# A change to a kernel

A Trainium2 kernel in raw Bass. Each change is traced through the code before it is run; then its result is given, and at the end why.

## The inputs

From the reference program:

~~~python
D_MODEL = 2048
BATCH = 1
SEQ = 512
DEPTH = 1
DEC_BATCH = 8
DEC_SEQ = 4
PAST_LEN = 4096
PAGE_SIZE = 128
HEAD_DIM = 128
N_META = 16
H_ATT = D_MODEL // 256
H_CONV = D_MODEL // 512
H_MLSTM = D_MODEL // 512
D_ATT = H_ATT * HEAD_DIM
D_CONV = H_CONV * HEAD_DIM
D_MLSTM = H_MLSTM * HEAD_DIM
D_MIX = D_ATT + D_CONV + D_MLSTM
CONV_WIDTH = 3
D_FF = 4 * D_MODEL
Q_BLOCK = 128
CHUNK = 128
D_IN = 3 * D_ATT + 3 * D_CONV + 4 * D_MLSTM + 2 * H_MLSTM
ALPHA = (2 * DEPTH) ** 0.25
BETA_INIT = (8 * DEPTH) ** -0.25
SB_SCALE = HEAD_DIM ** -0.5
SB_BIAS_INIT = -6.0
MLSTM_K_SCALE = HEAD_DIM ** -0.5
LN_EPS = 1e-5
RMS_EPS = 1e-6
kernel_name = 'hymba_sb_conv_mlstm_step'
_drawn_inputs = setup_inputs
def setup_inputs(seed: int = 0) -> dict:
    key = jax.random.key(seed)
    ks = jax.random.split(key, 23)
    f32 = jnp.float32
    n_pages = PAST_LEN // PAGE_SIZE
    n_phys = (DEC_BATCH * n_pages * 5) // 4
    def nrm(k, shape, scale=1.0):
        return jax.random.normal(k, shape, f32) * scale
    page_table = jax.random.permutation(ks[4], n_phys)[: DEC_BATCH * n_pages]
    page_table = page_table.reshape(DEC_BATCH, n_pages).astype(jnp.int32)
    return {
        'x_prompt': nrm(ks[0], (BATCH, SEQ, D_MODEL)),
        'x_sample': nrm(ks[1], (DEC_BATCH, DEC_SEQ, D_MODEL)),
        'cache_k': nrm(ks[2], (DEPTH, n_phys, PAGE_SIZE, H_ATT, HEAD_DIM)),
        'cache_v': nrm(ks[3], (DEPTH, n_phys, PAGE_SIZE, H_ATT, HEAD_DIM)),
        'page_table': page_table,
        'state_conv': nrm(ks[5], (DEPTH, DEC_BATCH, CONV_WIDTH - 1, D_CONV)),
        'state_C': nrm(ks[6], (DEPTH, DEC_BATCH, H_MLSTM, HEAD_DIM, HEAD_DIM), 0.1),
        'state_n': nrm(ks[7], (DEPTH, DEC_BATCH, H_MLSTM, HEAD_DIM), 0.1),
        'state_m': nrm(ks[8], (DEPTH, DEC_BATCH, H_MLSTM)),
        'meta_tokens': nrm(ks[9], (N_META, D_MODEL)),
        'w_in': nrm(ks[10], (DEPTH, D_MODEL, D_IN), D_MODEL ** -0.5),
        'sb_bias': SB_BIAS_INIT + nrm(ks[22], (DEPTH, H_ATT), 0.1),
        'conv_w': nrm(ks[11], (DEPTH, CONV_WIDTH, D_CONV), CONV_WIDTH ** -0.5),
        'b_i': nrm(ks[12], (DEPTH, H_MLSTM), 0.1),
        'b_f': 3.0 + nrm(ks[13], (DEPTH, H_MLSTM), 0.5),
        'g_mix': 1.0 + nrm(ks[14], (DEPTH, D_MIX), 0.05),
        'w_out': nrm(ks[15], (DEPTH, D_MIX, D_MODEL), BETA_INIT * D_MIX ** -0.5),
        'ln1_g': 1.0 + nrm(ks[16], (DEPTH, D_MODEL), 0.05),
        'ln1_b': nrm(ks[17], (DEPTH, D_MODEL), 0.02),
        'w_up': nrm(ks[18], (DEPTH, D_MODEL, D_FF), D_MODEL ** -0.5),
        'w_down': nrm(ks[19], (DEPTH, D_FF, D_MODEL), BETA_INIT * D_FF ** -0.5),
        'ln2_g': 1.0 + nrm(ks[20], (DEPTH, D_MODEL), 0.05),
        'ln2_b': nrm(ks[21], (DEPTH, D_MODEL), 0.02),
    }
def setup_inputs(seed=0):
    import zlib
    import numpy as np
    out = dict(_drawn_inputs(seed))
    spreads = {}
    factors = {'ln1_b': 2.687, 'ln2_b': 2.772}
    for name, (base, spread) in spreads.items():
        noise = np.random.default_rng([zlib.crc32(name.encode()), seed]).standard_normal(out[name].shape)
        drawn = base * np.exp(spread * noise) if base else spread * noise
        out[name] = __import__('jax').numpy.asarray(drawn.astype(out[name].dtype))
    for name, factor in factors.items():
        out[name] = (out[name] * factor).astype(out[name].dtype)
    return out
~~~

## The kernel

This version passes the check below. Parts that the changes do not touch are left out, as marked.

~~~python
import math
from contextlib import ExitStack
import concourse.bass as bass
from concourse import mybir
F32 = mybir.dt.float32
F32R = mybir.dt.float32r
I32 = mybir.dt.int32
ALU = mybir.AluOpType
ACT = mybir.ActivationFunctionType
P = 128
D = 2048
KT = D // P
KH = KT // 2
NMETA, SEQ = 16, 512
# ... lines 15 to 21 left out
TM = T - NMETA
HALF_M = TM // 2
# ... lines 24 to 38 left out
class Chain:
    def __init__(self, eng, sem, base=0):
        self.eng, self.sem, self.base, self.n = eng, sem, base, 0
    def __call__(self, ins):
        self.n += 1
        ins.then_inc(self.sem, 1)
        self.eng.wait_ge(self.sem, self.base + self.n)
    def restart(self, base):
        self.base, self.n = base, 0
# ... lines 48 to 103 left out
def phase_project(nc, dram, keep):
    ident, qs, o_dec = (keep[x] for x in ("ident", "qs", "o_dec"))
    base = keep["base"]
    keep["prj_sems"] = []
    RAW, WH, STAGE = 3, 3, 3
    XT = 4 * NTT
    with ExitStack() as ctx:
        def sb(name, shape, dt=F32):
            return ctx.enter_context(nc.sbuf_tensor("prj_" + name, shape, dt))
        def sem(name):
            keep["prj_sems"].append(nc.alloc_semaphore("prj_" + name))
            return keep["prj_sems"][-1]
# ... lines 116 to 147 left out
        S = ps("S", [P, 2, 512])
        O, X = ps("O", [P, 512]), ps("X", [P, 512])
        BANKS = [G[:, i, :] for i in range(4)] + [S[:, 0, :], S[:, 1, :], O[:, :], X[:, :]]
        x_in = [sem(f"x_in{i}") for i in range(NTT)]
        raw_full = [sem(f"raw_full{i}") for i in range(RAW)]
        stored = [sem(f"stored{i}") for i in range(STAGE)]
        k_in = [sem(f"k_in{i}") for i in range(2)]
        v_in = [sem(f"v_in{i}") for i in range(VR)]
        (x_ps, xh_done, xl_done, scratch_out, hi_done, lo_done, unit0_done, chunk_done, evac_done, consts, small_in, pages_in,
         table_in, kt_done, q_done, qk_done, p_done, dve, a_done, aT_ps, aT_done, av_done, o_copied, oT_ps,
         o_taken, gate_in, gate_dve, gate_act, gate_ps, gate_out, att_in) = (sem(x) for x in (
# ... lines 159 to 161 left out
        v_in += [sem(f"v_last{i}") for i in range(EXTRA)]
# ... lines 163 to 169 left out
        def is_stored(eng, u):
            eng.wait_ge(stored[place(u) % STAGE], 16 * (place(u) // STAGE + 1))
        w_in = dram["w_in"][0].rearrange("(k p) n -> p k n", p=P)
        def load_w(eng, n):
            if n >= RAW:
                eng.wait_ge(lo_done, n - RAW + 1)
# ... lines 176 to 183 left out
            eng.dma_start(out, src).then_inc(raw_full[n % RAW], 16)
# ... lines 185 to 321 left out
        def _(pe):
# ... lines 323 to 349 left out
            def chunk(n):
                pe.wait_ge(lo_done, n + 1)
# ... lines 352 to 434 left out
        def _(ac):
            A = nc.scalar.activation
            def high(n):
                ac.wait_ge(raw_full[n % RAW], 16 * (n // RAW + 1))
                if n >= WH:
                    ac.wait_ge(chunk_done, n - WH + 1)
                A(wh[n % WH][:, :, :], raw[n % RAW][:, :, :], ACT.Copy).then_inc(hi_done, 1)
# ... lines 442 to 451 left out
            def evac(u):
# ... lines 453 to 456 left out
                at = half_columns(u, 0).start
# ... lines 458 to 544 left out
        def _(dv):
# ... lines 546 to 550 left out
            def low(n):
                dv.wait_ge(hi_done, n + 1)
                V.tensor_tensor(wl[n % WH][:, :, :], raw[n % RAW][:, :, :], wh[n % WH][:, :, :].bitcast(F32),
                                ALU.subtract).then_inc(lo_done, 1)
# ... lines 555 to 645 left out
def phase_mix(nc, dram, keep, rest):
# ... lines 647 to 649 left out
    with ExitStack() as ctx:
        def sb(name, shape, dt=F32):
            return ctx.enter_context(nc.sbuf_tensor("mix_" + name, shape, dt))
        def sem(name):
            return ctx.enter_context(nc.semaphore("mix_" + name))
# ... lines 655 to 715 left out
        att_in = [sem(f"att_in{i}") for i in range(2)]
        cnv_in = [sem(f"cnv_in{i}") for i in range(2)]
        c0_in = [sem(f"c0_in{i}") for i in range(2)]
        kv_out = [sem(f"kv_out{i}") for i in range(2)]
        mls_in = [sem(f"mls_in{i}") for i in range(2)]
        (small_in, state_in, consts, w_in, state_ps, state_taken, cols_taken, rows_in, kvT_done, kv_act, s_done, p_done, a_done,
# ... lines 722 to 724 left out
         norm_done, w_hi0) = (sem(x) for x in (
# ... lines 726 to 740 left out
        def _(sp):
# ... lines 742 to 770 left out
            rows = dram["gate_scratch"]
            for m in range(HM):
                sp.dma_start(m_row[:, m, :], every_partition(rows[m, 0:T], T)).then_inc(rows_in, 16)
                sp.dma_start(sbc[:, m, :], every_partition(rows[m, T:T + NS], NS)).then_inc(rows_in, 16)
# ... lines 775 to 1352 left out
def phase_out(nc, dram, keep, big):
# ... lines 1354 to 1356 left out
    with ExitStack() as ctx:
# ... lines 1358 to 1370 left out
        def sem(name):
            return ctx.enter_context(nc.semaphore("out_" + name))
# ... lines 1373 to 1384 left out
        raw_full = [sem(f"raw_full{i}") for i in range(2)]
        xr_in = [sem(f"xr_in{i}") for i in range(2)]
        (hi_done, lo_done, unit_done, y_done, consts, small_in,
         hh_done, hl_done, total_done, shift_done, c_done, c2_done, c2_ps, sd1_done,
         x1_done, acc_done, stat_done, sub_done, mul_done, bc_ps, norm_done, dve) = (sem(x) for x in (
# ... lines 1390 to 1395 left out
        def _(sp):
            w_out = dram["w_out"][0].rearrange("(k p) n -> p k n", p=P)
            w_up = dram["w_up"][0].rearrange("(k p) n -> p k n", p=P)
            def load_w(n):
                src, u = (w_out, n % KT) if n < NPASS else (w_up, n - NPASS)
                for i, ks in enumerate(HALF_K):
                    sp.wait_ge(lo_done, 2 * (n - 2) + i + 1)
                    sp.dma_start(raw[n % 2][:, ks, :], src[:, ks, u * P:(u + 1) * P]).then_inc(raw_full[n % 2], 16)
            def load_x(j):
                c, u = divmod(j, KT)
                if j >= 2:
                    sp.wait_ge(y_done, j - 1)
                at = NMETA + c * HALF_M
                sp.dma_start(xr[j % 2][:, :, :], dram["x_scratch"][:, :, u:u + 1, at:at + HALF_M].rearrange("c p a t -> p (c a) t"))\
                    .then_inc(xr_in[j % 2], 16)
            for i in range(2):
                sp.sem_inc(raw_full[i], 32)
# ... lines 1413 to 1421 left out
            for i in range(2):
                sp.wait_ge(raw_full[i], 32 * (KT + 2))
        @block.gpsimd
        def _(po):
            G_ = nc.gpsimd
            G_.memset(eps[:, 1:2], LN_EPS).then_inc(consts, 1)
            for c, cols in enumerate(HALVES):
                for n in range(KT - 1):
                    po.wait_ge(y_done, KT * c + n + 1)
# ... lines 1431 to 1439 left out
        def _(pe):
# ... lines 1441 to 1445 left out
            def unit(j):
                c = j // KT
                pe.wait_ge(lo_done, 2 * (j + 1))
                if j >= 2:
                    pe.wait_ge(y_done, j - 1)
# ... lines 1451 to 1466 left out
            def mean(c):
# ... lines 1468 to 1470 left out
                pe.wait_ge(y_done, KT * (c + 1))
# ... lines 1472 to 1477 left out
            pe.wait_ge(lo_done, 2)
# ... lines 1479 to 1495 left out
            for m in range(2):
                pe.wait_ge(lo_done, 2 * (NPASS + m + 1))
# ... lines 1498 to 1512 left out
        def _(ac):
            A = nc.scalar.activation
            def split_part(n, i):
                if i == 0:
                    ac.wait_ge(raw_full[n % 2], 32 * (n // 2 + 1))
# ... lines 1518 to 1523 left out
            def high(h, c):
                A(cell(xh, h, c), hT[:, h, HALVES[c]], ACT.Copy).then_inc(hh_done, 1)
# ... lines 1526 to 1579 left out
            ac.wait_ge(raw_full[0], 32 * (KT + 2))
# ... lines 1581 to 1583 left out
        def _(dv):
            V = nc.vector
            step = Chain(dv, dve)
            def split_part(n, i):
                dv.wait_ge(hi_done, 2 * n + i + 1)
                V.tensor_tensor(pieces_l[n % 2][i], raw[n % 2][:, HALF_K[i], :], pieces_h[n % 2][i].bitcast(F32), ALU.subtract)\
                    .then_inc(lo_done, 1)
# ... lines 1591 to 1596 left out
            def residual(j):
# ... lines 1598 to 1602 left out
                V.scalar_tensor_tensor(out, xr[j % 2][:, 1, :], ALPHA, out, ALU.mult, ALU.add).then_inc(y_done, 1)
            def from_centre(n, c):
# ... lines 1605 to 1607 left out
                dv.wait_ge(y_done, KT * c + n + 1)
# ... lines 1609 to 1638 left out
            dv.sem_inc(lo_done, 2)
# ... lines 1640 to 1696 left out
            V.tensor_tensor(ring_l[0], raw[0][:, HALF_K[0], :], ring_h[0].bitcast(F32), ALU.subtract).then_inc(lo_done, 1)
CH = 6
NBLK = DFF // (2 * P)
NUP = NBLK - 2
NCHK = NUP // CH
NPAIR = KT // 2
def phase_ff(nc, dram, keep, big):
    xh, xl, raw, ring_h, ring_l, y, G = (big[x] for x in ("xh", "xl", "raw", "ring_h", "ring_l", "y", "G"))
    ident, base, region = keep["ident"], keep["base"], big["at"]
# ... lines 1706 to 1709 left out
    BY_FREE = (0, 2, 1, 3)
# ... lines 1711 to 1714 left out
    W = HALF_M
    Q = [raw[i // 2][:, KH * (i % 2):KH * (i % 2) + KH, :] for i in range(4)]
    all_raw = keep["raw"][:, :, :, :].rearrange("p a k n -> p (a k n)")
    with ExitStack() as ctx:
        def sem(name):
            return ctx.enter_context(nc.semaphore("ff_" + name))
# ... lines 1721 to 1727 left out
        NT, WIDE = 4, 512
        def over(name, shape, at, dt=F32):
# ... lines 1730 to 1738 left out
        SUMS = ("T1", "T3", "T2", "T4")
        COMBOS = 7
        PLACE = (6, 3, 4, 2, 0, 1, 5)
        made = [base[:, KT * T - 4 * W:KT * T + 4 * W], over("made1", [P, 8 * W], U_AT)[:, :]]
        split = [[base[:, (2 * i + j) * COMBOS * W:(2 * i + j + 1) * COMBOS * W] for j in range(2)] for i in range(2)]
        SLOT = 4 * CH * W
        NSLOTS = 20
        window = over("window", [P, NSLOTS, CH, W], region, F32R)
        AHEAD = NSLOTS - 2 * COMBOS
        last_at = 2 * COMBOS * (NCHK - 1)
        spare_at, fourth_at, after_at = (region + at % NSLOTS * SLOT for at in (last_at - AHEAD, last_at, last_at + 4))
        gain, offset = (over(f"vec{i}", [P, D], spare_at + 4 * i * D)[:, :] for i in range(2))
        gain_s, offset_s, rows, out_s = (over(f"sample{i}", [P, WIDE], spare_at + 8 * D + 4 * i * WIDE)[:, :] for i in range(4))
        ident_a, select, part_sum, mv, mv_s, eps = (
            over(x, [P, n], spare_at + 8 * D + 16 * WIDE + 4 * at)[:, :]
            for x, n, at in (("ident_a", P, 0), ("select", P, P), ("part_sum", 96, 2 * P), ("mv", 8, 3 * P), ("mv_s", 8, 3 * P + 8), ("eps", 1, 3 * P + 16)))
        stats, stats_s = (over(x, [P, 4, 6], spare_at + 8 * D + 16 * WIDE + 4 * at) for x, at in (("stats", 3 * P + 32), ("stats_s", 3 * P + 64)))
        uh_end, ul_end = (over(f"u{x}_end", [P, FB, TM], spare_at + 26624 + 4 * i * FB * TM, F32R)[:, :, :] for i, x in enumerate("hl"))
        out = [over(f"out{t}", [P, D], after_at + 4 * t * D)[:, :] for t in range(NT)]
        fourth_h, fourth_l = (over(f"fourth_{i}", [P, KH, P], fourth_at + 4 * i * KH * P, F32R)[:, :, :] for i in range(2))
        X = [[G[2 * i + d // 2][:, d % 2, :] for d in range(DOWN)] for i in range(2)]
        SAMPLE = MEAN = X[1][3]
        QUARTERS = [slice(WIDE * d, WIDE * (d + 1)) for d in range(DOWN)]
        DVE_AT = {x: n + 1 for n, x in enumerate(
            ("moments s", "square s", "moments 0", "centre 0", "scale s", "gain s", "out s", "out 0", "moments 1", "centre 1",
             "out 1", "moments 2", "centre 2", "out 2", "moments 3", "centre 3.0", "centre 3.1", "centre 3.2", "centre 3.3",
             "out 3.0", "out 3.1", "out 3.2", "out 3.3"))}
        ACT_AT = {x: n + 1 for n, x in enumerate(
            ("ident_a", "select", "rows", "sd s", "sd 0", "norm s", "sd 1", "sd 2", "sd 3"))}
        PE_AT = {"rows": 1, "mean": 2, "var": 3}
        POOL_AT = {"eps": 1, "half 0": 2, "half 1": 3, "part_sum": 4}
        raw_full = [sem(f"raw_full{i}") for i in range(4)]
        five_full = [sem(f"five_full{i}") for i in range(7)]
        spilled = [sem(f"spilled{i}") for i in range(2)]
        win_in = [sem(f"win_in{i}") for i in range(COMBOS)]
        y_in = [sem(f"y_in{i}") for i in range(2)]
        (hi_done, lo_done, up_done, sum_done, copied, added, relu_done, positive, uh_done, low_done, down_ps, y_done, turned,
         sums_made, combo_hi, combo_lo, y_out, small_in, sample_ps, end_act, end_dve, end_pool, dve, stored, third_made, first_made,
         made_here) = (
            sem(x) for x in ("hi_done lo_done up_done sum_done copied added relu_done positive uh_done low_done down_ps y_done turned "
                             "sums_made combo_hi combo_lo y_out small_in sample_ps end_act end_dve end_pool dve stored third_made first_made made_here".split()))
        block = ctx.enter_context(nc.Block())
        HALVES = [slice(0, HALF_M), slice(HALF_M, TM)]
        NLOW, NSPILL = 17, 4
        FIRST_ADDS = KT
        def part(slot, kp):
            h, c = divmod(slot, 2)
            return y[:, KH * h + 2 * kp:KH * h + 2 * kp + 2, HALVES[c]]
        def pair(x, i, kp):
            return x[i][:, 2 * kp:2 * kp + 2, :]
        def first_tile(t):
            return (t + KH) % KT
        def last_raw(d):
            return flat(Q[LAST_FREE[d]]).rearrange("p (k n) -> p k n", k=FB)
        def tokens(t):
            return slice(P * t, P * (t + 1))
        def base_of(g):
            return FIRST + UP * g
        def product_at(g, n):
            return DOWN + UP * g + n + 1
        def sums_of(g):
            return 4 * g
        def five_at(g, role):
            v = g - NUP
            return (6, v) if role == 3 else (2 * role + v % 2, v // 2)
        def in_halves(g, role):
            return role in (1, 2) and (g - NUP) % 2 == 1
        def weights_of(g, role):
            return Q[role] if g < NUP else ROLE[role][(g - NUP) % 2]
        def weights_in(g, role):
            if g < NUP:
                return raw_full[role], 16 * (g + 2)
            place, times = five_at(g, role)
            return five_full[place], (32 if in_halves(g, role) else 16) * (times + 1)
        def ring(x, n, wide):
            return x[n % RING] if wide else x[n % RING][:, 0:CH, :].rearrange("p (a b) n -> p a (b n)", a=3)
# ... lines 1815 to 1818 left out
        def block_u(b, k, c):
            at = 4 + 2 * (1 - k) + c
            return made[half_of(b)][:, at * W:(at + 1) * W]
# ... lines 1822 to 1825 left out
        def sum_of(b, name):
            at = SUMS.index(name)
            return made[half_of(b)][:, at * W:(at + 1) * W]
        def combos(b):
            return made[half_of(b)][:, 0:COMBOS * W]
        def banks_of(g):
            return [G[2 * ((g + 1) % 2) + i // 2][:, i % 2, 0:W] for i in range(4)]
# ... lines 1833 to 1838 stand in the diff
            w_down = dram["w_down"][0].rearrange("(b p) n -> p b n", p=P)
            w_pairs = dram["w_down"][0].rearrange("(b h p) n -> p h b n", h=2, p=P)
            def load_up(q, b):
                sp.dma_start(Q[q], w_up[:, KH * (q % 2):KH * (q % 2) + KH, (FB * b + q // 2) * P:(FB * b + q // 2 + 1) * P])\
                    .then_inc(raw_full[q], 16)
            def load_down(q, b, t):
                sp.dma_start(flat(Q[q]).rearrange("p (k n) -> p k n", k=FB), w_down[:, FB * b:FB * (b + 1), t * P:(t + 4) * P])\
                    .then_inc(raw_full[q], 16)
            def load_role(g, role):
                if g < NUP:
                    load_up(role, block_of(g))
                    return
                chunk, p = divmod(g - NUP, NPAIR)
                k0, cols = 1 + CH * chunk, slice((2 * p + role // 2) * P, (2 * p + role // 2 + 1) * P)
                landed, to = five_full[five_at(g, role)[0]], weights_of(g, role)
                if in_halves(g, role):
                    for i in range(2):
                        sp.dma_start(to[:, :, P * i:P * (i + 1)], w_pairs[:, role % 2, k0 + i:k0 + CH:2, cols]).then_inc(landed, 16)
                else:
                    sp.dma_start(to.rearrange("p a (b n) -> p (a b) n", n=P), w_pairs[:, role % 2, k0:k0 + CH, cols]).then_inc(landed, 16)
            def spill(b):
                i = half_of(b)
                chunk, k = divmod(b - 1, CH)
                sp.wait_ge(combo_lo, b)
# ... lines 1863 to 1872 stand in the diff
                sp.dma_start(y[:, 2 * p:2 * p + 2, :], dram["y_scratch"][:, 2 * p:2 * p + 2, :]).then_inc(y_in[p % 2], 16)
# ... lines 1874 to 1930 stand in the diff
            load_role(g + 2, 1)
            for v in range(NVISIT - 1):
                g = NUP + v
                chunk, p = divmod(v, NPAIR)
                more, border = chunk < NCHK - 1, p == NPAIR - 1
                if v > 0:
                    for role, n in ((0, 4), (2, 5), (1, 6)):
                        sp.wait_ge(lo_done, base_of(g - 1) + n + 1)
                        load_role(g + 1, role)
                early = AHEAD // 2
# ... lines 1941 to 1961 stand in the diff
                if v < NPAIR - 2:
                    if v == 1:
                        sp.wait_ge(spilled[1], 16 * NUP)
                    refill_y(v + 2)
                if v == NVISIT - NPAIR + 1:
                    sp.wait_ge(up_done, product_at(NGRP - NPAIR - 1, 6))
# ... lines 1968 to 1973 left out
            for d, ready in enumerate((base_of(NGRP - 2) + 7, base_of(NGRP - 1) + 5, base_of(NGRP - 1) + 5, base_of(NGRP - 1) + 6)):
                sp.wait_ge(lo_done, ready)
# ... lines 1976 to 1988 left out
            for q in range(4):
                sp.wait_ge(raw_full[q], 16 * NBLK)
            sp.wait_ge(stored, 16 * (DOWN + NT - 1 + DOWN))
        @block.tensor
        def _(pe):
# ... lines 1994 to 1998 left out
            def up_plain():
                for n, q in enumerate(BY_FREE):
                    pe.wait_ge(lo_done, n + 1)
# ... lines 2002 to 2006 left out
                    last.then_inc(up_done, 1)
            def down_first():
                for d in range(DOWN):
                    n = DOWN + d
                    pe.wait_ge(lo_done, n + 1)
# ... lines 2012 to 2014 left out
                    for i in range(4):
                        t = 4 * d + i
                        if t >= 2:
                            pe.wait_ge(y_done, t - 1)
                        else:
                            pe.wait_ge(copied, t + 1)
                        for c, cols in enumerate(HALVES):
# ... lines 2022 to 2025 left out
            def seven(g):
                banks, wide = banks_of(g), g < NUP
                v = g - NUP
                for n, (role, x) in enumerate(PRODUCTS):
                    pe.wait_ge(lo_done, base_of(g) + n + 1)
                    if n == 0:
                        if g == 0:
                            pe.wait_ge(copied, 4)
                        elif g == 1:
                            pe.wait_ge(y_done, FIRST_ADDS)
                        elif g < NUP + 2:
                            pe.wait_ge(added, 3 * (g - 1))
                            pe.wait_ge(copied, 4 + 4 * (g - 1))
                        else:
                            pe.wait_ge(y_done, y_adds(v - 1))
                    elif wide and n in (3, 5, 6):
                        pe.wait_ge(copied, 4 + 4 * g + {3: 1, 5: 3, 6: 4}[n])
                    elif n in (3, 5, 6):
                        pe.wait_ge(y_done, y_adds(v) + {3: 1, 5: 4, 6: 5}[n])
                    if wide:
                        hi, lo, nk = HI[x], LO[x], KH
                    else:
                        chunk, p = divmod(v, NPAIR)
                        if p == 0:
                            pe.wait_ge(win_in[n], 32 * (chunk + 1))
                        at = 2 * COMBOS * chunk + 2 * n
                        hi, lo = (window[:, (at + j) % NSLOTS, :, :] for j in range(2))
                        nk = CH
                    w_hi, w_lo = (x[(base_of(g) + n) % RING] for x in (ring_h, ring_l))
                    for k in range(nk):
                        last = third(banks[BANK_OF[n]], w_hi[:, k, :], w_lo[:, k, :], hi[:, k, :], lo[:, k, :],
                                     n in OPENS and k == 0, k == nk - 1, onto=n not in OPENS)
                    last.then_inc(up_done, 1)
            def samples():
                pe.wait_ge(relu_done, NBLK)
                for d in range(DOWN):
                    pe.wait_ge(raw_full[LAST_FREE[d]], 16 * NBLK)
                pe.wait_ge(y_done, y_adds(NVISIT))
# ... lines 2064 to 2073 left out
            def down_last(base):
# ... lines 2075 to 2077 left out
                for t in range(NT):
                    if t >= 2:
                        pe.wait_ge(end_dve, DVE_AT[f"centre {t - 2}"])
                    for d in range(DOWN):
                        if t == 0:
                            pe.wait_ge(lo_done, base + d + 1)
# ... lines 2084 to 2094 left out
                        if t == 0 and d == 2:
                            pe.wait_ge(end_act, ACT_AT["rows"])
# ... lines 2097 to 2108 left out
        def _(ac):
            A = nc.scalar.activation
            def high(n, src, wide=True):
                if n >= FIRST + RING:
                    ac.wait_ge(up_done, n - FIRST - RING + DOWN + 1)
                elif n >= DOWN + RING:
                    ac.wait_ge(down_ps, 4 * (n - DOWN - RING + 1))
                elif n >= RING:
                    ac.wait_ge(up_done, n - RING + 1)
                A(ring(ring_h, n, wide), src, ACT.Copy).then_inc(hi_done, 1)
            def take(m, out):
                A(two(out), G[m][:, :, 0:HALF_M], ACT.Copy).then_inc(copied, 1)
            def turn_high(x, kp, made, times):
                ac.wait_ge(made, times)
                A(pair(HI, x, kp), pair(WHOLE, x, kp), ACT.Copy).then_inc(turned, 1)
# ... lines 2124 to 2126 left out
            for n in range(1, 3):
                high(n, Q[BY_FREE[n]])
            ac.wait_ge(relu_done, 1)
            A(uh[:, :, :], u2, ACT.Copy).then_inc(uh_done, 1)
            for kp in range(4):
                turn_high(T3, kp, third_made, kp + 1)
                turn_high(T2, kp, made_here, 2 * kp + 1)
                turn_high(T4, kp, made_here, 2 * kp + 2)
                n = 3 + kp
                if n >= 4:
                    ac.wait_ge(raw_full[BY_FREE[n % 4]], 16)
                high(n, Q[BY_FREE[n % 4]])
            ac.wait_ge(up_done, DOWN)
# ... lines 2140 to 2149 stand in the diff
                else:
                    ac.wait_ge(sum_done, sums_of(g) + {3: 2, 4: 3, 5: 1, 6: 4}[n])
                high(base_of(g) + n, weights_of(g, PRODUCTS[n][0]), g < NUP)
            def copy(out, bank, g, n):
                ac.wait_ge(up_done, product_at(g, n))
                A(out, bank, ACT.Copy).then_inc(copied, 1)
            def next_high(g, n):
                if g + 1 < NGRP:
                    high_of(g + 1, n)
                else:
                    ac.wait_ge(raw_full[LAST_FREE[n]], 16 * NBLK)
                    ac.wait_ge(lo_done, base_of(NGRP - 1) + 7)
                    high(base_of(NGRP) + n, Q[LAST_FREE[n]])
# ... lines 2163 to 2167 left out
            def combos_high(b):
                i = half_of(b)
                ac.wait_ge(sums_made, 4 * b)
                if b <= 2:
                    ac.wait_ge(y_out, 16 * NSPILL)
                else:
                    ac.wait_ge(spilled[i], 32 * ((b - 1) // 2))
# ... lines 2175 to 2195 left out
            for v in range(NVISIT):
# ... lines 2197 to 2201 left out
                if v == NVISIT - NPAIR + 1:
                    ac.wait_ge(up_done, product_at(NGRP - NPAIR - 1, 6))
# ... lines 2204 to 2208 left out
            ac.wait_ge(raw_full[LAST_FREE[3]], 16 * NBLK)
            A(fourth_h, Q[LAST_FREE[3]], ACT.Copy).then_inc(hi_done, 1)
# ... lines 2211 to 2215 left out
            ac.wait_ge(sample_ps, PE_AT["rows"])
            A(rows, SAMPLE, ACT.Copy).then_inc(end_act, 1)
# ... lines 2218 to 2225 left out
            A(out_s, rows, ACT.Identity, scale=mv_s[:, 4:5], bias=mv_s[:, 5:6]).then_inc(end_act, 1)
            for t in range(1, NT):
                deviation(t)
        @block.vector
        def _(dv):
            V = nc.vector
            def low(n, src, wide=True):
                dv.wait_ge(hi_done, n + 1)
                V.tensor_tensor(ring(ring_l, n, wide), src, ring(ring_h, n, wide).bitcast(F32), ALU.subtract).then_inc(lo_done, 1)
            def relu_square(x):
                V.scalar_tensor_tensor(x, x, 0.0, x, ALU.max, ALU.mult).then_inc(relu_done, 1)
            def add_first(t):
                dv.wait_ge(down_ps, t + 1)
                out = two(y[:, first_tile(t), :])
                V.scalar_tensor_tensor(out, G[t % 2][:, :, 0:HALF_M], 1.0 / ALPHA, out, ALU.mult, ALU.add).then_inc(y_done, 1)
            def combine(out, in0, in1, op):
                V.tensor_tensor(out, in0, in1, op).then_inc(sum_done, 1)
            def accumulate(out, in1):
                V.tensor_tensor(out, out, in1, ALU.add).then_inc(added, 1)
            def make(x, in0, in1, op, kp):
                V.tensor_tensor(pair(WHOLE, x, kp), in0, in1, op).then_inc(made_here, 1)
            def turn_low(x, kp, n):
                dv.wait_ge(turned, n)
                V.tensor_tensor(pair(LO, x, kp), pair(WHOLE, x, kp), pair(HI, x, kp).bitcast(F32), ALU.subtract).then_inc(low_done, 1)
            def first_low(kp):
                turn_low(T1, kp, 13 + kp)
            def low_of(g, n):
                low(base_of(g) + n, weights_of(g, PRODUCTS[n][0]), g < NUP)
            def next_low(g, n):
                if g + 1 < NGRP:
                    low_of(g + 1, n)
                else:
                    low(base_of(NGRP) + n, Q[LAST_FREE[n]])
# ... lines 2259 to 2262 left out
            def third_sum(g):
                dv.wait_ge(sum_done, sums_of(g) + 1)
                dv.wait_ge(lo_done, base_of(g) + 2)
# ... lines 2266 to 2271 left out
            dv.sem_inc(lo_done, 1)
            dv.wait_ge(copied, 2)
            relu_square(u2)
            low(1, Q[BY_FREE[1]])
            dv.wait_ge(uh_done, 1)
            V.tensor_tensor(ul[:, :, :], u2, uh[:, :, :].bitcast(F32), ALU.subtract).then_inc(low_done, 1)
            low(2, Q[BY_FREE[2]])
            for kp in range(4):
                third, second = (pair(WHOLE, x, kp) for x in (T3, T2))
                dv.wait_ge(third_made, kp + 1)
                make(T2, third, part(0, kp), ALU.add, kp)
                dv.wait_ge(made_here, 2 * kp + 1)
                make(T4, part(2, kp), second, ALU.subtract, kp)
                turn_low(T3, kp, 3 * kp + 1)
                dv.wait_ge(made_here, 2 * kp + 2)
# ... lines 2287 to 2305 stand in the diff
            def last_add(g):
                dv.wait_ge(up_done, product_at(g, 6))
                dv.wait_ge(copied, 4 + 4 * g + 3)
                accumulate(block_u(block_of(g), 0, 1), banks_of(g)[2])
            second_sum(0)
            for g in range(NUP):
# ... lines 2312 to 2320 left out
                dv.wait_ge(up_done, product_at(g, 2))
# ... lines 2322 to 2328 left out
                dv.wait_ge(up_done, product_at(g, 5))
# ... lines 2330 to 2334 left out
            def to_y(out, src):
                V.scalar_tensor_tensor(out, src, 1.0 / ALPHA, out, ALU.mult, ALU.add).then_inc(y_done, 1)
            def last_to_y(g):
                v = g - NUP
                dv.wait_ge(up_done, product_at(g, 6))
                dv.wait_ge(y_done, y_adds(v) + 4)
                to_y(y[:, 2 * (v % NPAIR), HALVES[1]], banks_of(g)[2])
            for v in range(NVISIT):
# ... lines 2343 to 2351 left out
                dv.wait_ge(up_done, product_at(g, 0))
# ... lines 2353 to 2356 left out
                dv.wait_ge(up_done, product_at(g, 1))
                to_y(y[:, right, HALVES[0]], banks[3])
                low_of(g, 4)
                dv.wait_ge(up_done, product_at(g, 2))
                dv.wait_ge(y_done, y_adds(v) + 1)
                to_y(y[:, left, HALVES[0]], banks[1])
                low_of(g, 5)
                dv.wait_ge(up_done, product_at(g, 3))
                to_y(y[:, left, HALVES[1]], banks[0])
                low_of(g, 6)
                dv.wait_ge(up_done, product_at(g, 4))
# ... lines 2368 to 2373 left out
                dv.wait_ge(up_done, product_at(g, 5))
                dv.wait_ge(y_done, y_adds(v) + 5)
# ... lines 2376 to 2381 left out
            V.tensor_tensor(fourth_l, Q[LAST_FREE[3]], fourth_h.bitcast(F32), ALU.subtract).then_inc(lo_done, 1)
# ... lines 2383 to 2409 left out
            dv.wait_ge(end_act, ACT_AT["rows"])
# ... lines 2411 to 2438 left out
            for d, cols in enumerate(QUARTERS):
# ... lines 2440 to 2442 left out
            for d, cols in enumerate(QUARTERS):
# ... lines 2444 to 2446 left out
        def _(po):
# ... lines 2448 to 2450 left out
            for kp in range(4):
                G_.tensor_tensor(pair(WHOLE, T3, kp), part(3, kp), part(1, kp), ALU.subtract).then_inc(third_made, 1)
            po.wait_ge(up_done, DOWN)
            for kp in range(4):
                G_.tensor_tensor(pair(WHOLE, T1, kp), part(1, kp), part(0, kp), ALU.subtract).then_inc(first_made, 1)
            for b in range(1, NUP + 1):
                po.wait_ge(relu_done, b + 1)
                if b == 1:
                    po.wait_ge(y_out, 16 * NSPILL)
                elif b > 2:
                    po.wait_ge(combo_lo, b - 2)
                made_sum(sum_of(b, "T3"), block_u(b, 1, 1), block_u(b, 0, 1), ALU.subtract)
                made_sum(sum_of(b, "T1"), block_u(b, 0, 1), block_u(b, 0, 0), ALU.subtract)
                po.wait_ge(sums_made, 4 * b - 3)
# ... lines 2465 to 2470 stand in the diff
                G_.tensor_tensor(part_sum[:, NS * i:NS * (i + 1)], ident[:, 2 * NS * i:2 * NS * i + NS], ident[:, 2 * NS * i + NS:2 * NS * (i + 1)],
                                 ALU.add).then_inc(end_pool, 1)
            po.wait_ge(end_pool, POOL_AT["half 1"])
            G_.tensor_tensor(part_sum[:, 2 * NS:3 * NS], part_sum[:, 0:NS], part_sum[:, NS:2 * NS], ALU.add).then_inc(end_pool, 1)
def phase_mlp(nc, dram, keep):
    with ExitStack() as ctx:
# ... lines 2477 to 2479 left out
        for n, name in (("ring_h", "wh"), ("ring_l", "wl")):
            two_slots, third = keep[name + "0"], ctx.enter_context(nc.sbuf_tensor(f"big_{name}2", [P, KH, P], F32R))
            big[n] = [two_slots[:, 0:KH, :], two_slots[:, KH:KT, :], third[:, :, :]]
        big["at"] = -(-nc.sbuf_base // 32) * 32
        for n, j in (("h", 0), ("l", 1)):
            tiles = [nc.alloc_sbuf_tensor_at(f"big_x{n}{i}", [P, KH, HALF_M], F32R, offset=big["at"] + (at + j) * COMBO)[:, :, :]
                     for i, at in enumerate(COMBO_AT)]
# ... lines 2487 to 2502 left out
        base = sb("base", [P, KT * T + 2 * TM])
# ... lines 2504 to 2527 left out
def kernel(**inputs):
# ... lines 2529 to 2532 left out
    arrays, dram = {}, {}
# ... lines 2534 to 2536 left out
        dram[name] = nc.dram_tensor("in_" + name, a.shape, mybir.dt.from_np(a.dtype), kind="ExternalInput").ap()
    for name, shape in _OUTS:
        dram[name] = nc.dram_tensor("out_" + name, shape, F32, kind="ExternalOutput").ap()
    dram["x_scratch"] = nc.dram_tensor("x_scratch", (2, P, KT, T), F32, kind="Internal").ap()
    dram["prj_scratch"] = nc.dram_tensor("prj_scratch", (NUNIT, P, T), F32, kind="Internal").ap()
    dram["gate_scratch"] = nc.dram_tensor("gate_scratch", (HM, T + NS), F32, kind="Internal").ap()
    dram["y_scratch"] = nc.dram_tensor("y_scratch", (P, KT, TM), F32, kind="Internal").ap()
    dram["u_scratch"] = nc.dram_tensor("u_scratch", (NCHK, 2, 7, P, CH, HALF_M), F32, kind="Internal").ap()
# ... lines 2545 to 2547 left out
~~~

## The check

Each version is built for the chip and then run in the instruction-level simulator with its race detector on. The run must end, and the outputs must be finite and agree with the reference within bounds. A version can fail by a data race, a semaphore race, a deadlock, NaN or inf, wrong values, a read of memory that it has not written, or a refusal by the build. The simulator fills memory that was never written with NaN and refuses most reads of bytes that still belong to an earlier tile.

## Change 1, to the kernel above

~~~diff
--- before.py
+++ after.py
@@ -1833,6 +1833,10 @@
         def y_adds(v):
             return FIRST_ADDS + 7 * v
         u2_end = made[half_of(LAST_BLK)][:, 4 * W:8 * W].rearrange("p (a n) -> p a n", a=FB)
+        def fill_window(eng, chunk, n, j):
+            at = 2 * COMBOS * chunk + 2 * n + j
+            eng.dma_start(window[:, at % NSLOTS, :, :].bitcast(F32), dram["u_scratch"][chunk, j, PLACE[n]])\
+                .then_inc(win_in[n], 16)
         @block.sync
         def _(sp):
             w_up = dram["w_up"][0].rearrange("(k p) n -> p k n", p=P)
@@ -1863,10 +1867,6 @@
                 for j in range(2):
                     sp.dma_start(dram["u_scratch"][chunk, j, :, :, k, :].rearrange("c p t -> p c t"),
                                  split[i][j].rearrange("p (c t) -> p c t", c=COMBOS)).then_inc(spilled[i], 16)
-            def fill_window(chunk, n, j):
-                at = 2 * COMBOS * chunk + 2 * n + j
-                sp.dma_start(window[:, at % NSLOTS, :, :].bitcast(F32), dram["u_scratch"][chunk, j, PLACE[n]])\
-                    .then_inc(win_in[n], 16)
             def refill_y(p):
                 if p >= 2:
                     sp.wait_ge(y_done, y_adds(p - 2) + 1)
@@ -1874,57 +1874,36 @@
             for d in range(DOWN):
                 sp.wait_ge(lo_done, d + 1)
                 load_down(BY_FREE[d], 0, first_tile(4 * d))
+            def spill_y(i):
+                rows = slice(KT // NSPILL * i, KT // NSPILL * (i + 1))
+                sp.dma_start(dram["y_scratch"][:, rows, :], y[:, rows, :]).then_inc(y_out, 16)
             for d in range(DOWN):
                 sp.wait_ge(lo_done, DOWN + d + 1)
                 load_role(0, BY_FREE[d])
-            def spill_y(i):
-                rows = slice(KT // NSPILL * i, KT // NSPILL * (i + 1))
-                sp.dma_start(dram["y_scratch"][:, rows, :], y[:, rows, :]).then_inc(y_out, 16)
-            sp.wait_ge(y_done, FIRST_ADDS)
-            spill_y(3)
+            for i in range(NSPILL):
+                sp.wait_ge(y_done, KT // NSPILL * (i + 1))
+                spill_y(first_tile(KT // NSPILL * i) // (KT // NSPILL))
             for g in range(NUP - 1):
                 sp.wait_ge(lo_done, base_of(g) + 5)
                 load_role(g + 1, 0)
-                if g == 0:
-                    spill_y(0)
                 sp.wait_ge(sum_done, sums_of(g) + 4)
                 load_role(g + 1, 3)
-                if g == 0:
-                    spill_y(1)
                 sp.wait_ge(lo_done, base_of(g) + 6)
                 load_role(g + 1, 2)
-                if g == 0:
-                    spill_y(2)
                 sp.wait_ge(lo_done, base_of(g) + 7)
                 load_role(g + 1, 1)
                 spill(g + 1)
             g = NUP - 1
-            def fill_first(product, places):
-                sp.wait_ge(up_done, product_at(g, product))
-                for at in places:
-                    fill_window(0, at // 2, at % 2)
-            for i in range(2):
-                sp.wait_ge(spilled[i], 32 * (CH // 2))
-            fill_first(0, (0, 1))
             sp.wait_ge(sum_done, sums_of(g) + 4)
             load_role(g + 1, 3)
-            fill_first(1, (2, 3))
-            sp.wait_ge(lo_done, base_of(g) + 5)
-            load_role(g + 1, 0)
-            fill_first(1, (4,))
-            fill_first(2, (5,))
-            sp.wait_ge(lo_done, base_of(g) + 6)
-            load_role(g + 1, 2)
-            fill_first(2, (6, 7))
+            for role, n in ((0, 4), (2, 5)):
+                sp.wait_ge(lo_done, base_of(g) + n + 1)
+                load_role(g + 1, role)
             sp.wait_ge(y_out, 16 * NSPILL)
             sp.wait_ge(spilled[0], 16 * NUP)
             refill_y(0)
             sp.wait_ge(lo_done, base_of(g) + 7)
             load_role(g + 1, 1)
-            fill_first(3, (8, 9))
-            fill_first(4, (10, 11))
-            fill_first(4, (12,))
-            fill_first(5, (13,))
             sp.wait_ge(up_done, product_at(g, 6))
             load_role(g + 2, 0)
             load_role(g + 2, 2)
@@ -1941,21 +1920,21 @@
                 if more and border:
                     sp.wait_ge(up_done, product_at(g, 0))
                     for j in range(2):
-                        fill_window(chunk + 1, early, j)
+                        fill_window(sp, chunk + 1, early, j)
                 sp.wait_ge(sum_done, sums_of(g) + 4)
                 load_role(g + 1, 3)
                 if more and border:
                     for n in range(early + 1, COMBOS):
                         sp.wait_ge(up_done, product_at(g, n - early))
                         for j in range(2):
-                            fill_window(chunk + 1, n, j)
+                            fill_window(sp, chunk + 1, n, j)
                 elif more and 3 <= p < 3 + early:
                     if p == 3:
                         for i in range(2):
                             sp.wait_ge(spilled[i], 32 * (CH // 2) * (chunk + 2))
                         sp.wait_ge(up_done, product_at(g - 4, 6))
                     for j in range(2):
-                        fill_window(chunk + 1, p - 3, j)
+                        fill_window(sp, chunk + 1, p - 3, j)
                 if v == 0:
                     refill_y(1)
                     spill(NUP)
@@ -2140,10 +2119,10 @@
             ac.wait_ge(low_done, 1)
             for m in range(2):
                 take(2 + m, u2[:, 1 - m, :])
+            ac.wait_ge(raw_full[BY_FREE[3]], 16)
+            high(7, Q[BY_FREE[3]])
             for kp in range(4):
                 turn_high(T1, kp, first_made, kp + 1)
-            ac.wait_ge(raw_full[BY_FREE[3]], 16)
-            high(7, Q[BY_FREE[3]])
             def high_of(g, n):
                 if n in (0, 1, 2):
                     ac.wait_ge(*weights_in(g, PRODUCTS[n][0]))
@@ -2287,19 +2266,19 @@
                 turn_low(T2, kp, 3 * kp + 2)
                 turn_low(T4, kp, 3 * kp + 3)
                 low(3 + kp, Q[BY_FREE[(3 + kp) % 4]])
-            for t in range(3):
+            for t in range(5):
                 add_first(t)
-            for kp in range(4):
-                first_low(kp)
-                add_first(3 + kp)
             low(7, Q[BY_FREE[3]])
-            add_first(7)
+            for t in (5, 6):
+                add_first(t)
             dv.wait_ge(copied, 4)
             relu_square(u2)
-            add_first(8)
+            for t in (7, 8):
+                add_first(t)
             low_of(0, 0)
-            for t in (9, 10, 11, 12):
-                add_first(t)
+            for kp in range(4):
+                add_first(9 + kp)
+                first_low(kp)
             low_of(0, 1)
             for t in (13, 14, 15):
                 add_first(t)
@@ -2465,6 +2444,12 @@
                 made_sum(sum_of(b, "T2"), sum_of(b, "T3"), block_u(b, 0, 0), ALU.add)
                 po.wait_ge(sums_made, 4 * b - 1)
                 made_sum(sum_of(b, "T4"), block_u(b, 1, 0), sum_of(b, "T2"), ALU.subtract)
+            for i in range(2):
+                po.wait_ge(spilled[i], 32 * (CH // 2))
+            for product, places in enumerate(((0, 1), (2, 3, 4), (5, 6, 7), (8, 9), (10, 11, 12), (13,))):
+                po.wait_ge(up_done, product_at(NUP - 1, product))
+                for at in places:
+                    fill_window(po, 0, at // 2, at % 2)
             po.wait_ge(up_done, product_at(NGRP - NPAIR - 1, 6))
             G_.memset(eps, LN_EPS).then_inc(end_pool, 1)
             for i in range(2):
~~~

### Trace

1. The diff, hunk by hunk.
 - `fill_window` moves to block scope and takes `eng`. It touches `window`, `u_scratch` and `win_in`.
 - SP: `spill_y` now runs four times, gated by `y_done` 4, 8, 12, 16. `fill_first` disappears. `load_role` keeps its waits at group NUP-1.
 - SP, later chunks: the same fills, with `sp` passed in.
 - ACT: `high(7)` moves in front of the four `turn_high(T1, ...)`.
 - DVE: the `add_first` and `first_low` calls are reordered. This touches `y`, `down_ps`, `turned`, `y_done` and `low_done`.
 - Pool: after the sums loop it waits for `spilled` and `up_done`, then issues the 14 fills of chunk 0.

2. Spill rows. `first_tile(t)` is `(t + KH) % KT`, with KH 8 and KT 16. For i=0, `first_tile(0)` is 8 and 8//4 is 2, so rows 8..11 are spilled after `y_done` reaches 4. Adds 0..3 wrote tiles 8..11. For i=1 it is tile 12, rows 12..15, after 8. For i=2 it is tile 0, rows 0..3, after 12. For i=3 it is rows 4..7 after 16. Each row group is complete when it is read. `y_out` still reaches 64, the value that `16 * NSPILL` asks for. These reads are ordered.

3. Could the SP waits starve the weight loads? The four `load_role(0, ...)` calls come before the `y_done` waits. Group 0 therefore has its weights without any spill. `load_role(1, 0)` follows `y_done` 16, which depends only on the down products and on weights already loaded. There is no cycle there.

4. Can the reordered DVE list stall? `high(7)` takes the branch `n >= DOWN + RING` (ring of 3) and needs `down_ps` 4. DVE runs adds 0..4 first, and PE's t=4 needs `lo_done` 6, which the loop ending in low(6) has supplied. `low(7)` then runs, and adds 5 and 6 follow. Add 8 needs `down_ps` 9. PE's t=8 has d=2, which needs `lo_done` 7 and `y_done` 7, both available. `high(8)` needs `down_ps` 8, which is reached. `high(9)` needs `down_ps` 12; t=11 needs `y_done` 10, given by add 9. `first_low(kp)` waits for `turned` 13+kp, which ACT supplies before `high(8)`. Add 12 needs d=3 and `lo_done` 8, given by low(7). No cycle shows.

5. Who reads `y` while the adds write it? Pool runs `po.wait_ge(up_done, DOWN)` and then, for kp=0..3, `G_.tensor_tensor(pair(WHOLE, T1, kp), part(1, kp), part(0, kp), ALU.subtract).then_inc(first_made, 1)`. `part(slot, kp)` with slots 0 and 1 has h=0, so it is `y[:, 2*kp:2*kp+2, ...]`. kp=0 reads tiles 0 and 1 in both halves, and kp=3 reads tiles 6 and 7. These must be the values from before the down product is added. Add t writes `first_tile(t)`: adds 0..7 write tiles 8..15, which is safe against T1. Add 8 writes tile 0, add 9 tile 1, add 15 tile 7.

6. How was add 8 ordered before? `first_low(kp)` calls `turn_low(T1, kp, 13 + kp)`, which waits for `turned` 13..16. Those increments come from ACT after `ac.wait_ge(made, times)` on `first_made` 1..4. All four came before `add_first(8)`, so every Pool read had finished. `low(7)` carried the same order, because `high(7)` stood behind the four T1 turns.

7. How is it ordered now? The DVE order is adds 0..4, low(7), adds 5 and 6, `copied` 4, `relu_square`, adds 7 and 8, `low_of(0, 0)`, then `add_first(9 + kp)` with `first_low(kp)`. The question is whether anything before add 8 implies `first_made` >= 1.
 - low(7) waits for `hi_done` 8. `high(7)` is now issued ahead of the T1 turns, so it carries nothing from `first_made`.
 - `copied` 4 comes from `take(2 + m, ...)`, also ahead of the turns.
 - `down_ps` 9 comes from PE t=8, whose printed waits are `lo_done` 7 and `y_done` 7. Both go back to DVE and ACT work ahead of the turns.
 - SP loads hang on `lo_done` only.
 - Earlier Pool results reach the others through `third_made`, which covers T3 and not T1.
 Lines 2012 to 2014 in `down_first` are left out. A wait there for a T1 entry of `low_done` would stop this version, since no T1 low is made before add 9.

8. Adds 9 to 15 are covered. `low_of(0, 0)` waits for `hi_done` 9. Taking group 0's first high as issued after the T1 turns, that implies `first_made` 4, because ACT is a strict FIFO. Only add 8 lies outside. Its write of `y[:, 0, :]` by DVE and the Pool read of tiles 0 and 1 for kp=0 are on different engines with no semaphore path. Both become possible after `up_done` 4. The Trainium skill's architecture page says that engines run in parallel and synchronise only through semaphores.

9. Would values also go wrong? On a usual schedule Pool begins its T1 read just after `up_done` 4, while add 8 comes after many matmuls, so the numbers probably stay right. The ordering is missing all the same.

10. Pool fills. Waits for `spilled` at 96 cover blocks 1, 3, 5 and 2, 4, 6. `combos_high` serialises successive spills of one half, so no mixed count satisfies them. Places 0..13 follow the products that release them: product 0 frees 0, 1; product 1 frees 2..4; product 2 frees 5..7; product 3 frees 8, 9; product 4 frees 10..12; product 5 frees 13. These are the old pairs. Each `win_in[n]` gets 32. The F32 bitcast of `window` makes a plain copy, legal from GpSimd. Chunk 1's first SP fill takes slots 14 and 15, disjoint from these.

11. Could the fills deadlock? They sit behind `relu_done` NUP+1 for b=NUP. PE's first visit needs `win_in[0]`, so the relu of block NUP must not wait for that visit. The ACT lines that issue it are left out. Nothing printed closes a cycle.

12. Weighing. The spills, the fills and the stall checks hold on the printed lines. The lost edge from Pool's `first_made` 1 to `add_first(8)` on tile 0 is certain in the wait graph and is met early in the phase. The forecast is a data race on `y`, reported before any value differs. The residual doubt is a wait hidden in the left-out PE lines.

Verdict before the run: it fails with a data race (chance of passing: 17 in 100).

### Result

The version failed with a data race.

~~~text
RaceCondition: Single-core race (core 0)
WRITE(base) without proper synchronization with prior op READ(base) which is Pool instruction #239, but this WRITE is only synchronized with Pool instructions through #238.
Prior Instruction I-37974 :  PL TensorTensor wait:S[ff_up_done]>=4 out=[dt.float32@ff_whole1_20738_set:[[2176, 128], [1, 544]]] in=[dt.float32@base_set+288:[[10048, 128], [560, 2], [1, 272]], dt.float32@base_set+16:[[10048, 128], [560, 2], [1, 272]]] op=AluOpType.subtract  update:S[ff_first_made]++1
Current Instruction I-35278 : DVE TensorScalarPtr wait:S[ff_down_ps]>=9 out=[dt.float32@base_set+16:[[10048, 128], [1, 544]]] in=[dt.float32@big_G0_set:[[1024, 128], [512, 2], [1, 272]], 0.8408964152537146, dt.float32@base_set+16:[[10048, 128], [1, 544]]] op0=AluOpType.mult reverse0=False op1=AluOpType.add reverse1=False apply_transpose=False is_tensor_scalar_addr=False is_scalar_tensor_tensor=True is_tensor_tensor_scan=False negate_second_output=False  update:S[ff_y_done]++1
~~~

## Trying a fix

Steps 7 and 8 found this: Pool #239 is the kp=0 T1 subtraction reading `base`, and the DVE write waiting for `ff_down_ps` 9 is `add_first(8)`. It needs `first_made` 1; adds 9 to 15 already follow `hi_done` 9, behind the T1 turns.

~~~diff
--- before.py
+++ after.py
@@ -2274,6 +2274,7 @@
             dv.wait_ge(copied, 4)
             relu_square(u2)
-            for t in (7, 8):
-                add_first(t)
+            add_first(7)
+            dv.wait_ge(first_made, 1)
+            add_first(8)
             low_of(0, 0)
             for kp in range(4):
~~~

The wait puts the Pool read of tiles 0 and 1 before the write of tile 0. Pool needs only `up_done` 4 for it, so no cycle arises, and its later increments of `first_made` follow the counted one. The open risk is a hidden fault: `low(7)` no longer implies the T1 lows, which now precede only `low_of(0, 1)`, and the product order is left out. The Pool fills are also untested. A pass is more likely than not. Chance of passing: 77 in 100.

The patched version stopped with an error in the simulator.

~~~text
RuntimeError: Attempt to update semaphore #139 ff_win_in0 but it's being used by a software dma
~~~

### A second try, on top of the first

The race on `base` is no longer reported, so another fault it hid shows. The message says semaphore #139, `ff_win_in0`, was to be updated while it is used by a software DMA. In `fill_window`, `.then_inc(win_in[n], 16)` serves every chunk. The added line `fill_window(po, 0, at // 2, at % 2)` makes chunk 0 a Pool DMA, the software kind, whereas `fill_window(sp, chunk + 1, p - 3, j)` later increments `win_in[0]` from SP, the hardware kind. All seven `win_in` share the slip. A repair can keep the two kinds on separate semaphores. Seven `first_in` for chunk 0 leave its fills on Pool; PE then waits for `first_in[n]` 32 in chunk 0, and for `win_in[n]` 32 * chunk afterwards.

~~~diff
--- before.py
+++ after.py
@@ -1772,4 +1772,5 @@
         spilled = [sem(f"spilled{i}") for i in range(2)]
         win_in = [sem(f"win_in{i}") for i in range(COMBOS)]
+        first_in = [sem(f"first_in{i}") for i in range(COMBOS)]
         y_in = [sem(f"y_in{i}") for i in range(2)]
         (hi_done, lo_done, up_done, sum_done, copied, added, relu_done, positive, uh_done, low_done, down_ps, y_done, turned,
@@ -1837,5 +1838,5 @@
             at = 2 * COMBOS * chunk + 2 * n + j
             eng.dma_start(window[:, at % NSLOTS, :, :].bitcast(F32), dram["u_scratch"][chunk, j, PLACE[n]])\
-                .then_inc(win_in[n], 16)
+                .then_inc(win_in[n] if chunk else first_in[n], 16)
         @block.sync
         def _(sp):
@@ -2027,5 +2028,5 @@
                         chunk, p = divmod(v, NPAIR)
                         if p == 0:
-                            pe.wait_ge(win_in[n], 32 * (chunk + 1))
+                            pe.wait_ge(*((win_in[n], 32 * chunk) if chunk else (first_in[n], 32)))
                         at = 2 * COMBOS * chunk + 2 * n
                         hi, lo = (window[:, (at + j) % NSLOTS, :, :] for j in range(2))
~~~

Each semaphore now has one kind of DMA. Two fills per product give 32 on both sets, and chunk 1 starts `win_in` from zero, so the waits match. The risks are seven more semaphores against the limit, a left-out line that counts on `win_in`, and a later race that the stop hid. Number 139 suggests room, and every printed use is changed, so a pass is likely. Chance of passing: 80 in 100.

The patched version passed the check.

The run confirms both cures under this check: `add_first(8)` follows Pool's read, and no `win_in` has two kinds of DMA. The patched version was not run on a chip. Only the overlap of add 8 with the first T1 read is given up; the new order and the Pool fills stay. No hunk was tested alone, and the room for seven more semaphores, inferred from number 139, is borne out only by the build.

## Why change 1 failed

The rule for the race comes from the first message and from the Trainium skill's architecture page: engines are ordered only by semaphores, and unsynchronised access to one memory is a real hazard. In the passing kernel `first_low(kp)`, with its waits for `turned` 13 to 16, stood before add 8, and `low(7)` carried the same order. A chip could therefore give T1 some updated values if Pool lags; whether it does is not run.

The second fault has its own rule, from the second message: in this simulator a semaphore may not be incremented from elsewhere while it is being used by a software DMA. Before the change every printed fill was issued from SP, so each `win_in[n]` had one kind of DMA. The counts alone do not show a race: SP's first chunk 1 fill stands behind `lo_done` waits for visit 2, and by then PE has passed its `win_in[n]` waits for chunk 0, which are in visit 0. The message reports a rule about who may update the semaphore; whether a chip would give wrong results with the shared one is not shown. The Trainium skill's page on DMA likewise advises one dedicated semaphore for a DMA.

The trace in hindsight. Steps 5 to 7 decided the reported race: add 8 writes tile 0, Pool's kp=0 reads it, and no wait before add 8 reaches `first_made`.

Step 8 rested on an assumed place of group 0's first high, step 11 on left-out ACT lines, and step 9's "probably stay right" is a guess about timing. Step 3's "depends only" is too narrow: `y_done` 16 also stands behind the `first_low` calls, which wait for Pool's T1 sums through `turned`. Those sums need `up_done` 4 and no spill, so its finding of no cycle stands. Step 7's doubt about left-out PE lines is settled: the failing run reached add 8 and reported the race there.

Step 10 checked counts, slots and the legality of the copy, but not that SP goes on incrementing the same `win_in[n]`. Step 12's claim that the fills hold on the printed lines is therefore false. The race hid that fault until the first try. The patched version passed with the new order and the Pool fills, which bears out the stall checks of steps 4 and 11 for it. The second run shows that Pool and SP could not share `win_in`.

To carry over. When a change moves instructions that wait on another engine's result past an in-place write, list every wait left before that write and check that one still covers the other engine's reads of the old bytes. When it moves a DMA to another engine, check also who else increments that DMA's semaphore.
